# Two-layer trunk with pooling, spatial-gate and stick-breaking attention mixers

A Trainium2 kernel in Tile, and a series of changes to it. Each change is traced through the code, then its result is given.

The kernel holds the time-reversed activations transposed, in two column halves of 512 tokens, and runs each product with a weight matrix on TensorE as three F32R matmuls over high and low parts. In each layer, projections for later head pairs are traced as fill steps between 32 attention units; `sticks` makes the weights with sigmoids and a product scan, and `attend` transposes them and multiplies by the values. The pooling and gating mixers, the output projection and a squared-ReLU MLP in eight groups of four up tiles follow. The `w_in`, `w_out` and `w_up` tiles stream through the list `ready`, and each of these loads passes a two-slot `raw` tag and two-slot `wh` and `wl` tags; `w_down` loads share `raw`. Slots per tag and the tracked reads and writes of each tile order the engines.

## The reference

~~~python
import jax, jax.numpy as jnp
from jax import lax
import numpy as np
D_MODEL = 1024
BATCH = 1
SEQ = 1024
DEPTH = 2
MIX_WIDTH = D_MODEL
POOL_WIDTH = D_MODEL // 4
SG_WIDTH = D_MODEL // 4
SB_WIDTH = D_MODEL // 2
POOL_WINDOWS = (2, 4, 8, 16)
N_POOL_GROUPS = len(POOL_WINDOWS)
POOL_GW = POOL_WIDTH // N_POOL_GROUPS
CHUNK = 128
SG_HEADS = 4
SG_HD = SG_WIDTH // SG_HEADS
SB_HD = 64
SB_HEADS = SB_WIDTH // SB_HD
Q_BLOCK = 128
IN_COLS = POOL_WIDTH + 2 * SG_WIDTH + 3 * SB_WIDTH
D_FF = 4 * D_MODEL
EPS = 1e-6
kernel_name = "hybrid_pool_sgmlp_stickbreak_block"
def rms_norm(x, g):
    xf = x.astype(jnp.float32)
    y = xf * lax.rsqrt(jnp.mean(xf * xf, axis=-1, keepdims=True) + EPS)
    return (y * g.astype(jnp.float32)).astype(x.dtype)
def pool_mixer(h, w_grp, scale):
    B, S, _ = h.shape
    hf = h.astype(jnp.float32)
    cs = jnp.cumsum(hf, axis=1)
    t = jnp.arange(S)
    pooled = []
    for gi, w in enumerate(POOL_WINDOWS):
        c = cs[..., gi * POOL_GW:(gi + 1) * POOL_GW]
        lag = jnp.pad(c, ((0, 0), (w, 0), (0, 0)))[:, :S]
        cnt = jnp.minimum(t + 1, w).astype(jnp.float32)[None, :, None]
        pooled.append((c - lag) / cnt)
    d = (jnp.concatenate(pooled, axis=-1) - hf).astype(h.dtype)
    d = d.reshape(B, S, N_POOL_GROUPS, POOL_GW)
    y = jnp.einsum('bsgc,gcd->bsgd', d, w_grp).reshape(B, S, POOL_WIDTH)
    return y * scale
def spatial_gate(z, g_norm, w_s, b_s):
    B, S, _ = z.shape
    u, v = z[..., :SG_WIDTH], z[..., SG_WIDTH:]
    v = rms_norm(v, g_norm)
    v = v.reshape(B, S // CHUNK, CHUNK, SG_HEADS, SG_HD)
    mask = jnp.tril(jnp.ones((CHUNK, CHUNK), dtype=w_s.dtype))
    sv = jnp.einsum('hts,bnshc->bnthc', w_s * mask, v)
    sv = sv + b_s.T[None, None, :, :, None]
    return u * sv.reshape(B, S, SG_WIDTH)
def stick_breaking_attention(q, k, v):
    B, S, _ = q.shape
    nb = S // Q_BLOCK
    q = q.reshape(B, S, SB_HEADS, SB_HD).transpose(0, 2, 1, 3)
    k = k.reshape(B, S, SB_HEADS, SB_HD).transpose(0, 2, 1, 3)
    v = v.reshape(B, S, SB_HEADS, SB_HD).transpose(0, 2, 1, 3)
    qb = q.reshape(B, SB_HEADS, nb, Q_BLOCK, SB_HD).transpose(2, 0, 1, 3, 4)
    inv_sqrt_d = 1.0 / np.sqrt(SB_HD).astype(np.float32)
    tk = jnp.arange(S)
    def block(args):
        i, qi = args
        z = jnp.einsum('bhqd,bhkd->bhqk', qi, k).astype(jnp.float32) * inv_sqrt_d
        tq = i * Q_BLOCK + jnp.arange(Q_BLOCK)
        causal = (tk[None, :] < tq[:, None])[None, None]
        log_beta = jax.nn.log_sigmoid(z)
        log_1m = jnp.where(causal, jax.nn.log_sigmoid(-z), 0.0)
        after = lax.cumsum(log_1m, axis=3, reverse=True) - log_1m
        a = jnp.where(causal, jnp.exp(log_beta + after), 0.0)
        return jnp.einsum('bhqk,bhkd->bhqd', a.astype(v.dtype), v)
    out = lax.map(block, (jnp.arange(nb), qb))
    return out.transpose(1, 0, 3, 2, 4).reshape(B, S, SB_WIDTH)
def setup_inputs(seed: int = 0) -> dict:
    key = jax.random.key(seed)
    ks = jax.random.split(key, 16)
    f32 = jnp.float32
    nrm = lambda k, shape, s: jax.random.normal(k, shape, f32) * s
    return {
        "x": jax.random.normal(ks[0], (BATCH, SEQ, D_MODEL), f32),
        "norm1": 1.0 + nrm(ks[1], (DEPTH, D_MODEL), 0.02),
        "w_in": nrm(ks[2], (DEPTH, D_MODEL, IN_COLS), D_MODEL ** -0.5),
        "pool_w": nrm(ks[3], (DEPTH, N_POOL_GROUPS, POOL_GW, POOL_GW), POOL_GW ** -0.5),
        "pool_scale": 1.0 + nrm(ks[4], (DEPTH, POOL_WIDTH), 0.02),
        "sg_norm": 1.0 + nrm(ks[5], (DEPTH, SG_WIDTH), 0.02),
        "sg_w": nrm(ks[6], (DEPTH, SG_HEADS, CHUNK, CHUNK), 0.5 * CHUNK ** -0.5),
        "sg_b": 1.0 + nrm(ks[7], (DEPTH, SG_HEADS, CHUNK), 0.1),
        "w_out": nrm(ks[8], (DEPTH, MIX_WIDTH, D_MODEL), MIX_WIDTH ** -0.5),
        "norm2": 1.0 + nrm(ks[9], (DEPTH, D_MODEL), 0.02),
        "w_up": nrm(ks[10], (DEPTH, D_MODEL, D_FF), D_MODEL ** -0.5),
        "w_down": nrm(ks[11], (DEPTH, D_FF, D_MODEL), 0.5 * D_FF ** -0.5),
        "final_norm": 1.0 + nrm(ks[12], (D_MODEL,), 0.02),
    }
def reference(x, norm1, w_in, pool_w, pool_scale, sg_norm, sg_w, sg_b, w_out, norm2, w_up, w_down, final_norm):
    c1 = POOL_WIDTH
    c2 = c1 + 2 * SG_WIDTH
    c3 = c2 + SB_WIDTH
    c4 = c3 + SB_WIDTH
    for l in range(DEPTH):
        h = rms_norm(x, norm1[l])
        proj = h @ w_in[l]
        a_in, b_in = proj[..., :c1], proj[..., c1:c2]
        q, k, v = proj[..., c2:c3], proj[..., c3:c4], proj[..., c4:]
        ya = pool_mixer(a_in, pool_w[l], pool_scale[l])
        yb = spatial_gate(jax.nn.gelu(b_in), sg_norm[l], sg_w[l], sg_b[l])
        yc = stick_breaking_attention(q, k, v)
        x = x + jnp.concatenate([ya, yb, yc], axis=-1) @ w_out[l]
        h = rms_norm(x, norm2[l])
        x = x + jnp.square(jax.nn.relu(h @ w_up[l])) @ w_down[l]
    return rms_norm(x, final_norm)
_drawn_inputs = setup_inputs
def setup_inputs(seed=0):
    import zlib
    import numpy as np
    out = dict(_drawn_inputs(seed))
    spreads = {}
    factors = {'norm1': 3.154, 'pool_scale': 6.15, 'sg_norm': 8.0, 'norm2': 4.087, 'final_norm': 2.892}
    for name, (base, spread) in spreads.items():
        noise = np.random.default_rng([zlib.crc32(name.encode()), seed]).standard_normal(out[name].shape)
        drawn = base * np.exp(spread * noise) if base else spread * noise
        out[name] = __import__('jax').numpy.asarray(drawn.astype(out[name].dtype))
    for name, factor in factors.items():
        out[name] = (out[name] * factor).astype(out[name].dtype)
    return out
~~~

## The kernel

This version passes the check below.

~~~python
import concourse.bass as bass
import concourse.tile as tile
from concourse import mybir
from concourse.masks import make_identity
F32 = mybir.dt.float32
F32R = mybir.dt.float32r
AF = mybir.ActivationFunctionType
ALU = mybir.AluOpType
PSUM = bass.MemoryType.PSUM
P = 128
S = 1024
D = 1024
KT = D // P
CH = 512
NB = S // P
DEPTH = 2
NFT = 32
GRP = 4
NS = 4
NA = 8
NBIG = 4
BLK = (15, 11, 7, 3)
def SCHED(fill, spread, vs, p0, v_steps, qk_steps):
    fill[0] = p0 + vs[0:4]
    fill[2] = vs[4:6]
    fill[3] = vs[6:8]
    spread(qk_steps(1), 4, 8)
    spread(qk_steps(2), 8, 16)
    vs = v_steps(1)
    fill[15] += vs[0:2]
    fill[16] = vs[2:4]
    spread(vs[4:8], 17, 20)
    spread(qk_steps(3), 19, 24)
MULS = "p"
EPS = 1e-6
WINDOWS = ((2, 4), (8, 16))
PADW = 16
GELU_A = 0.044715
GELU_B = 1.5957691216057308
ISQ = 0.125
C_N1 = 0
C_N2 = C_N1 + DEPTH * KT
C_NF = C_N2 + DEPTH * KT
C_PS = C_NF + KT
C_IC = C_PS + DEPTH * 2
C_END = C_IC + 2 * PADW
def trunk_kernel(tc, xT, w_in, w_out, w_up, w_down, pool_w, sgw, sgb, sgn, cst, outT):
    nc = tc.nc
    per = tc.alloc_tile_pool(name="per", bufs=1) if False else None
    from contextlib import ExitStack
    with ExitStack() as ctx:
        per = ctx.enter_context(tc.tile_pool(name="per", bufs=1))
        pps = ctx.enter_context(tc.tile_pool(name="pps", bufs=1, space=PSUM))
        ident = per.tile([P, P], F32, name="ident")
        make_identity(nc, ident)
        ones = per.tile([P, 2], F32, name="ones")
        nc.vector.memset(ones, 1.0)
        mhalf = per.tile([P, 4], F32, name="mhalf")
        nc.vector.memset(mhalf, -0.5)
        cs = per.tile([P, C_END], F32, name="cs")
        nc.sync.dma_start(cs, cst)
        uid = [0]
        def nm(s):
            uid[0] += 1
            return f"{s}_{uid[0]}"
        def t512(tag, bufs, dt=F32, pool=None):
            return (pool or per).tile([P, CH], dt, tag=tag, name=nm(tag), bufs=bufs)
        def tmp():
            return t512("tmp", 4)
        def psj():
            return pps.tile([P, CH], F32, tag="pj", name=nm("pj"), bufs=2)
        MUL = tuple({"p": nc.gpsimd, "v": nc.vector}[e] for e in MULS)
        misc = [None]
        def psm():
            return misc[0]()
        xh, xl, rbc, rst = {}, {}, {}, {}
        acc = {}
        def split(hi, lo, src):
            nc.scalar.copy(hi, src)
            nc.vector.tensor_sub(lo, src, hi.bitcast(F32))
        def put_x(k, c, src, gain):
            g = cs[:, gain + k : gain + k + 1]
            h = t512("xh", 16, F32R)
            nc.scalar.activation(h, src, AF.Copy, scale=g)
            lo = t512("xl", 16, F32R)
            nc.vector.scalar_tensor_tensor(
                out=lo, in0=src, scalar=g, in1=h.bitcast(F32), op0=ALU.mult, op1=ALU.subtract
            )
            xh[k, c], xl[k, c] = h, lo
        def add_sq(k, c, src, two=None):
            if k == 0:
                acc[c] = []
            new = len(acc[c]) <= int(two is not None)
            if new:
                acc[c].append(t512("th", 2, F32, two) if acc[c] else t512("rbc", 3))
            a = acc[c][k % len(acc[c])]
            sq = a if new else tmp()
            if two is None or k % 2:
                nc.scalar.activation(sq, src, AF.Square)
            else:
                nc.gpsimd.tensor_mul(sq, src, src)
            if not new:
                (nc.vector if two is not None and k % 2 else nc.gpsimd).tensor_add(a, a, sq)
        def rms(c):
            ps = psm()
            n = len(acc[c])
            for b in range(4):
                for i, a in enumerate(acc[c]):
                    nc.tensor.matmul(
                        ps[:, 2 * b : 2 * b + 2], a[:, b * P : (b + 1) * P], ones, start=i == 0, stop=i == n - 1
                    )
            r = per.tile([P, 4], F32, tag="rst", name=nm("rst"), bufs=4)
            nc.vector.tensor_scalar(
                out=r, in0=ps[:, 0:8].rearrange("p (b two) -> p b two", two=2)[:, :, 0],
                scalar1=1.0 / D, scalar2=EPS, op0=ALU.mult, op1=ALU.add,
            )
            nc.gpsimd.tensor_tensor(out=r, in0=r, in1=mhalf, op=ALU.pow)
            pb = psm()
            for b in range(4):
                nc.tensor.matmul(pb[:, b * P : (b + 1) * P], r[:, b : b + 1].broadcast_to([P, P]), ident, start=True, stop=True)
            bc = t512("rbc", 3)
            nc.scalar.copy(bc, pb)
            rst[c], rbc[c] = r, bc
        def load_w(src, pool=None, tag="w", bufs=2):
            raw = per.tile([P, D], F32, tag="raw", name=nm("raw"), bufs=2)
            nc.sync.dma_start(raw, src)
            pool = pool or per
            h = pool.tile([P, D], F32R, tag=tag + "h", name=nm(tag + "h"), bufs=bufs)
            lo = pool.tile([P, D], F32R, tag=tag + "l", name=nm(tag + "l"), bufs=bufs)
            split(h, lo, raw)
            return h, lo
        def mm3(ps, wx, first, last):
            n = len(wx)
            for i, ((ah, al), (bh, bl)) in enumerate(wx):
                nc.tensor.matmul(ps, ah, bh, start=first and i == 0, stop=False)
                nc.tensor.matmul(ps, ah, bl, start=False, stop=False)
                nc.tensor.matmul(ps, al, bh, start=False, stop=last and i == n - 1)
        def proj(w, c):
            ps = psj()
            mm3(
                ps,
                [((w[0][:, k * P : (k + 1) * P], w[1][:, k * P : (k + 1) * P]), (xh[k, c], xl[k, c])) for k in range(KT)],
                True, True,
            )
            return ps
        def proj_tok(w2, c, o, out):
            for k in range(KT):
                xs_ = tuple(t[k, c][:, o * P : (o + 1) * P] for t in (xh, xl))
                ws_ = tuple(t[:, (k % 4) * 256 : (k % 4 + 1) * 256] for t in w2[k // 4])
                mm3(out, [(xs_, ws_)], k == 0, k == KT - 1)
        def tok_steps(w2, start, evac):
            bank = []
            def step(c, o):
                if o == 0:
                    start(c)
                if o % 2 == 0:
                    bank.append(psj())
                out = bank[-1][:, (o % 2) * 256 : (o % 2) * 256 + 256]
                proj_tok(w2, c, o, out)
                evac(c, o, out)
                if (c, o) == (0, 3):
                    prefetch()
            return [lambda c=c, o=o: step(c, o) for c in (1, 0) for o in range(4)]
        xd = ctx.enter_context(tc.tile_pool(name="xd", bufs=1, space=bass.MemoryType.DRAM))
        xres = {}
        for k in range(KT):
            for c in (1, 0):
                xres[0, k, c] = xT[k * P : (k + 1) * P, c * CH : (c + 1) * CH]
                xres[1, k, c] = xd.tile([P, CH], F32, tag=f"xd{k}{c}", name=f"xd_{k}_{c}")
        order = []
        for l in range(DEPTH):
            order += [w_in[l, i] for i in (4, 0, 12, 13, 5, 1, 6, 2, 14, 15, 7, 3, 8, 9, 16, 17, 10, 11)]
            order += [w_out[l, i] for i in (4, 5, 6, 7, 0, 1, 2, 3)]
            order += [w_up[l, i] for i in range(NFT)]
        ready = []
        def prefetch():
            if order:
                ready.append(load_w(order.pop(0)))
        def next_w(ahead=True):
            if not ready:
                prefetch()
            w = ready.pop(0)
            if ahead:
                prefetch()
            return w
        def next_two():
            return [next_w(False), next_w(False)]
        for l in range(DEPTH):
            yp = tc.tile_pool(name=f"yp{l}", bufs=1, side="right", reuse_waits="tile")
            yp_ = yp.__enter__()
            yatt = {}
            arp = tc.tile_pool(name=f"ar{l}", bufs=1, side="right", reuse_waits="tile")
            ar = arp.__enter__()
            with (
                tc.tile_pool(name=f"at{l}", bufs=1, reuse_waits="tile") as at,
                tc.tile_pool(name=f"ap{l}", bufs=1, space=PSUM, reuse_waits="tile") as ap,
            ):
                misc[0] = lambda: ap.tile([P, CH], F32, tag="z", name=nm("z"), bufs=3)
                v2, kx, qh, ql = {}, {}, {}, {}
                HI = (slice(0, 64), slice(64, 128))
                LO = (slice(64, 128), slice(0, 64))
                def v_steps(hf):
                    w2 = []
                    def start(c):
                        if not w2:
                            w2.extend(next_two())
                        for pr in (2 * hf, 2 * hf + 1):
                            v2[pr, c] = (at if pr == 3 else ar).tile(
                                [P, 4, 2, P], F32R, tag=("v0", "v1", "v0", "v3")[pr], name=nm("v"), bufs=2
                            )
                    def evac(c, o, ps):
                        for i in range(2):
                            t = v2[2 * hf + i, c]
                            p3 = ps[:, i * P : (i + 1) * P].rearrange("p (h d) -> p h d", h=2)
                            sc = rst[c][:, o : o + 1]
                            nc.scalar.activation(t[:, o, :, 0:64], p3, AF.Copy, scale=sc)
                            nc.vector.scalar_tensor_tensor(
                                out=t[:, o, :, 64:128], in0=p3, scalar=sc,
                                in1=t[:, o, :, 0:64].bitcast(F32), op0=ALU.mult, op1=ALU.subtract,
                            )
                    return tok_steps(w2, start, evac)
                def k_evac(pr, c, ps):
                    t = tmp()
                    nc.vector.tensor_mul(t, ps, rbc[c])
                    for h in range(2):
                        kt = t512(f"kx{pr % 2}", 4, F32R, at if pr % 2 else ar)
                        nc.scalar.copy(kt[HI[h]], t[HI[h]])
                        nc.vector.tensor_sub(kt[LO[h]], t[HI[h]], kt[HI[h]].bitcast(F32))
                        kx[pr, h, c] = kt
                def q_evac(pr, c, ps):
                    t = tmp()
                    nc.vector.tensor_mul(t, ps, rbc[c])
                    qlo = t512("ql", 2, F32R, at)
                    for h in range(2):
                        qt = t512("qh", 4, F32R, at)
                        nc.scalar.copy(qt[HI[h]], t[HI[h]])
                        nc.gpsimd.tensor_scalar(
                            out=qt[LO[h]], in0=t[HI[h]], scalar1=1.0, scalar2=0.0, op0=ALU.mult, op1=ALU.add
                        )
                        nc.vector.tensor_sub(qlo[HI[h]], t[HI[h]], qt[HI[h]].bitcast(F32))
                        qh[pr, h, c] = qt
                    ql[pr, c] = qlo
                def qk_steps(pr):
                    w = []
                    def step(c, evac, new):
                        if new:
                            w.append(next_w())
                        evac(pr, c, proj(w[-1], c))
                    return [
                        lambda c=c, evac=evac: step(c, evac, c == 1) for evac in (k_evac, q_evac) for c in (1, 0)
                    ]
                def sticks(pr, h, i):
                    c, o = divmod(i, 4)
                    qs = slice(o * P, (o + 1) * P)
                    prev, res = None, {}
                    for kc in ((0, 1) if c == 0 else (1,)):
                        lo = o * P if kc == c else 0
                        w = CH - lo
                        z = ap.tile([P, CH], F32, tag="z", name=nm("z"), bufs=3)
                        kt = kx[pr, h, kc]
                        nc.tensor.matmul(z[:, 0:w], qh[pr, h, c][:, qs], kt[:, lo:CH], start=True, stop=False)
                        nc.tensor.matmul(z[:, 0:w], ql[pr, c][HI[h], qs], kt[HI[h], lo:CH], start=False, stop=True)
                        s = t512("s", NS, F32, at)
                        a = t512("a", NA, F32, at)
                        nc.scalar.activation(s[:, lo:CH], z[:, 0:w], AF.Sigmoid, scale=-ISQ)
                        nc.scalar.activation(a[:, lo:CH], z[:, 0:w], AF.Sigmoid, scale=ISQ)
                        if prev is None:
                            for t, fill in ((s, 1.0), (a, 0.0)):
                                nc.gpsimd.affine_select(
                                    out=t[:, lo : lo + P], in_=t[:, lo : lo + P], pattern=[[1, P]],
                                    compare_op=ALU.is_gt, fill=fill, base=0, channel_multiplier=-1,
                                )
                        else:
                            nc.gpsimd.tensor_mul(a[:, 0:1], a[:, 0:1], prev[:, CH - 1 : CH])
                        sl = s[:, lo:CH]
                        nc.vector.tensor_tensor_scan(
                            sl, sl, sl, 1.0 if prev is None else prev[:, CH - 1 : CH], ALU.mult, ALU.bypass
                        )
                        eng = MUL[turn[0] % len(MUL)]
                        turn[0] += 1
                        eng.tensor_mul(a[:, lo + 1 : CH], a[:, lo + 1 : CH], s[:, lo : CH - 1])
                        prev = s
                        res[kc] = a
                    return res
                def attend(pr, c, j, h, aw):
                    po = ap.tile([P, CH], F32, tag="av", name=nm("av"), bufs=1)
                    kbs = [2 * j + 1, 2 * j] + list(range(2 * j + 2, NB))
                    for u in range(0, len(kbs), 2):
                        pt = ap.tile([P, CH], F32, tag="t", name=nm("t"), bufs=2)
                        wd, spans = 0, []
                        for kb in kbs[u : u + 2]:
                            b0 = wd
                            for qq in range(2):
                                if kb < 2 * j + qq:
                                    continue
                                kc, ko = divmod(kb, 4)
                                nc.tensor.transpose(pt[:, wd : wd + P], aw[qq][kc][:, ko * P : (ko + 1) * P], ident)
                                wd += P
                            spans.append((kb, b0, wd))
                        th = t512("th", 2, F32R, at)
                        nc.scalar.copy(th[:, 0:wd], pt[:, 0:wd])
                        tl = t512("tl", 2, F32R, at)
                        nc.vector.tensor_sub(tl[:, 0:wd], pt[:, 0:wd], th[:, 0:wd].bitcast(F32))
                        for kb, b0, b1 in spans:
                            vv = v2[pr, kb // 4][:, kb % 4, h, :]
                            out = po[:, 0 : b1 - b0]
                            nc.tensor.matmul(out, vv, th[:, b0:b1], start=kb == kbs[0], stop=False)
                            nc.tensor.matmul(out, vv, tl[:, b0:b1], start=False, stop=kb == kbs[-1])
                    if (pr, c) not in yatt:
                        yatt[pr, c] = t512("y", 8, F32, yp_)
                    ysl = slice((j % 2) * 256, (j % 2) * 256 + 256)
                    yt = at.tile([P, 256], F32, tag="yt", name=nm("yt"), bufs=2)
                    nc.scalar.copy(yt[HI[h]], po[LO[h], 0:256])
                    nc.vector.tensor_add(yatt[pr, c][HI[h], ysl], po[HI[h], 0:256], yt[HI[h]])
                turn = [0]
                xs = {}
                def load_x(c, ks):
                    for k in ks:
                        xs[k, c] = t512(*(("a", NA) if len(xs) % 12 < 8 else ("s", NS)), F32, at)
                        nc.sync.dma_start(xs[k, c], xres[0, k, c])
                def use_x(c):
                    for k in range(KT):
                        put_x(k, c, xs[k, c], C_N1)
                    for k in range(KT):
                        add_sq(k, c, xs[k, c], at)
                if l == 0:
                    load_x(1, range(1))
                    prefetch()
                    load_x(1, range(1, 4))
                    prefetch()
                    load_x(1, range(4, 8))
                    use_x(1)
                    load_x(0, range(8))
                wkq = next_two()
                pkq = [psj(), psj()]
                for k in range(KT):
                    for w, ps in zip(wkq, pkq):
                        mm3(ps, [(tuple(t[:, k * P : (k + 1) * P] for t in w), (xh[k, 1], xl[k, 1]))], k == 0, k == KT - 1)
                rms(1)
                if l == 0:
                    use_x(0)
                rms(0)
                k_evac(0, 1, pkq[0])
                q_evac(0, 1, pkq[1])
                units = [(pr, c, j, h) for pr in range(4) for c, j in ((1, 3), (1, 2), (0, 1), (0, 0)) for h in range(2)]
                fill = {}
                def spread(steps, lo, hi):
                    cost = [BLK[units[n][2]] for n in range(lo, hi)]
                    done, tot = 0, 0
                    for n in range(lo, hi):
                        tot += cost[n - lo]
                        upto = -(-len(steps) * tot // sum(cost))
                        fill.setdefault(n, []).extend(steps[done:upto])
                        done = upto
                vs = v_steps(0)
                def p0_step(i):
                    (k_evac, q_evac)[i](0, 0, proj(wkq[i], 0))
                    prefetch()
                p0 = [lambda: p0_step(0), lambda: p0_step(1)]
                SCHED(fill, spread, vs, p0, v_steps, qk_steps)
                pend = None
                for n, (pr, c, j, h) in enumerate(units):
                    aw = [sticks(pr, h, 2 * j + e) for e in range(2)]
                    if pend is not None:
                        attend(*pend)
                    for f in fill.get(n, ()):
                        f()
                    pend = (pr, c, j, h, aw)
                attend(*pend)
            arp.__exit__(None, None, None)
            pop = tc.tile_pool(name=f"po{l}", bufs=1, space=PSUM, reuse_waits="tile")
            pop_ = pop.__enter__()
            def pso():
                return pop_.tile([P, CH], F32, tag="po", name=nm("po"), bufs=4)
            def psg():
                return pop_.tile([P, CH], F32, tag="pg", name=nm("pg"), bufs=2)
            misc[0] = psg
            gq = tc.tile_pool(name=f"gq{l}", bufs=1, side="right", reuse_waits="tile")
            gq_ = gq.__enter__()
            yq = tc.tile_pool(name=f"yq{l}", bufs=1, side="right", reuse_waits="tile")
            yq_ = yq.__enter__()
            yh, yl = {}, {}
            def split_y(half):
                for k in range(4):
                    for c in (1, 0):
                        if half == 1:
                            src = yatt[k, c]
                        elif k < 2:
                            src = pa[k][:, c * CH : (c + 1) * CH]
                        else:
                            src = xu[k - 2, c]
                        h, lo = t512("yh", 8, F32R, yq_), t512("yl", 8, F32R, yq_)
                        split(h, lo, src)
                        yh[4 * half + k, c], yl[4 * half + k, c] = h, lo
            def out_proj(half, evac):
                for mp in range(4):
                    w = next_w()
                    for me in range(2):
                        m = 2 * mp + me
                        for c in (1, 0):
                            ps = pso()
                            mm3(
                                ps,
                                [
                                    (
                                        tuple(t[:, (me * 4 + k) * P : (me * 4 + k + 1) * P] for t in w),
                                        (yh[4 * half + k, c], yl[4 * half + k, c]),
                                    )
                                    for k in range(4)
                                ],
                                True, True,
                            )
                            evac(m, c, ps)
            x1 = {}
            def first(m, c, ps):
                xr = tmp()
                nc.sync.dma_start(xr, xres[l, m, c])
                x1[m, c] = t512("xh", 16)
                nc.vector.tensor_add(x1[m, c], ps, xr)
            with tc.tile_pool(name=f"mx{l}", bufs=1, reuse_waits="tile") as mx:
                def big(dt=F32):
                    return mx.tile([P, S + PADW], dt, tag="big", name=nm("big"), bufs=NBIG)
                pa, xg, xu = [], {}, {}
                for i in range(2):
                    w = next_w()
                    a = gq_.tile([P, S + PADW], F32, tag="pa", name=nm("pa"), bufs=2)
                    nc.vector.memset(a[:, S : S + PADW], 0.0)
                    for c in (1, 0):
                        ps = proj(w, c)
                        nc.vector.tensor_mul(a[:, c * CH : (c + 1) * CH], ps, rbc[c])
                    pa.append(a)
                w2 = []
                def gstart(c):
                    if not w2:
                        w2.extend(next_two())
                    xg[c] = gq_.tile([P, S], F32, tag="xg", name=nm("xg"), bufs=2)
                def gevac(c, o, ps):
                    nc.scalar.activation(xg[c][:, o * 256 : (o + 1) * 256], ps, AF.Copy, scale=rst[c][:, o : o + 1])
                for f in tok_steps(w2, gstart, gevac):
                    f()
                for pr in range(2):
                    w = next_w()
                    for c in (1, 0):
                        ps = proj(w, c)
                        xu[pr, c] = t512("xu", 4, F32, gq_)
                        nc.vector.tensor_mul(xu[pr, c], ps, rbc[c])
                pw = tmp()[:, 0:256].rearrange("p (i d) -> p i d", i=2)
                nc.gpsimd.memset(pw, 0.0)
                for g in range(4):
                    r = slice((g % 2) * 64, (g % 2) * 64 + 64)
                    nc.sync.dma_start(pw[r, g // 2, r], pool_w[l, g])
                pwh = mx.tile([P, 2, P], F32R, name="pwh")
                nc.scalar.copy(pwh, pw)
                pwl = mx.tile([P, 2, P], F32R, name="pwl")
                nc.vector.tensor_sub(pwl, pw, pwh.bitcast(F32))
                for i in range(2):
                    a = pa[i]
                    cur, ln, wdw = a, S + PADW, 1
                    sums = {}
                    while wdw < WINDOWS[i][1]:
                        rows = slice(64, 128) if 2 * wdw == WINDOWS[i][1] else slice(0, 128)
                        nx = big()
                        ln -= wdw
                        nc.gpsimd.tensor_add(nx[rows, 0:ln], cur[rows, 0:ln], cur[rows, wdw : wdw + ln])
                        cur = nx
                        wdw *= 2
                        sums[wdw] = cur
                    E0 = S - PADW
                    for e in range(2):
                        rows = slice(64 * e, 64 * e + 64)
                        win = WINDOWS[i][e]
                        sm = sums[win]
                        ic = cs[rows, C_IC + i * PADW : C_IC + (i + 1) * PADW]
                        nc.vector.tensor_mul(sm[rows, E0:S], sm[rows, E0:S], ic)
                        nc.vector.tensor_sub(a[rows, E0:S], sm[rows, E0:S], a[rows, E0:S])
                        nc.vector.scalar_tensor_tensor(
                            out=a[rows, 0:E0], in0=sm[rows, 0:E0], scalar=1.0 / win, in1=a[rows, 0:E0],
                            op0=ALU.mult, op1=ALU.subtract,
                        )
                    dh = big(F32R)
                    nc.scalar.copy(dh[:, 0:S], a[:, 0:S])
                    dl = big(F32R)
                    nc.vector.tensor_sub(dl[:, 0:S], a[:, 0:S], dh[:, 0:S].bitcast(F32))
                    psc = cs[:, C_PS + 2 * l + i : C_PS + 2 * l + i + 1]
                    for c in (1, 0):
                        csl = slice(c * CH, (c + 1) * CH)
                        ps = psg()
                        mm3(ps, [((pwh[:, i, :], pwl[:, i, :]), (dh[:, csl], dl[:, csl]))], True, True)
                        nc.scalar.activation(a[:, csl], ps, AF.Copy, scale=psc)
                sw = tmp().rearrange("p (h t) -> p h t", h=4)
                nc.sync.dma_start(sw, sgw[l])
                nc.gpsimd.affine_select(
                    out=sw, in_=sw, pattern=[[0, 4], [-1, P]], compare_op=ALU.is_ge, fill=0.0,
                    base=0, channel_multiplier=1,
                )
                swh = mx.tile([P, 4, P], F32R, name="swh")
                nc.scalar.copy(swh, sw)
                swl = mx.tile([P, 4, P], F32R, name="swl")
                nc.vector.tensor_sub(swl, sw, swh.bitcast(F32))
                sb = mx.tile([P, 2, P], F32, name="sb")
                nc.sync.dma_start(sb, sgb[l])
                gn = mx.tile([P, 256], F32, name="gn")
                nc.sync.dma_start(gn, sgn[l].partition_broadcast(P))
                def gelu(dst, src, t):
                    nc.gpsimd.tensor_mul(t, src, src)
                    nc.gpsimd.tensor_scalar(out=t, in0=t, scalar1=GELU_A, scalar2=1.0, op0=ALU.mult, op1=ALU.add)
                    nc.gpsimd.tensor_mul(t, t, src)
                    nc.scalar.activation(t, t, AF.Sigmoid, scale=GELU_B)
                    nc.vector.tensor_mul(dst, src, t)
                for c in (1, 0):
                    x = xg[c]
                    t = big()[:, 0:S]
                    gelu(x, x, t)
                    ss = mx.tile([P, 4], F32, tag="ss", name=nm("ss"), bufs=2)
                    for o in range(4):
                        nc.scalar.activation(
                            t[:, o * 256 : (o + 1) * 256], x[:, o * 256 : (o + 1) * 256], AF.Square,
                            accum_out=ss[:, o : o + 1],
                        )
                    nc.vector.tensor_scalar(out=ss, in0=ss, scalar1=1.0 / 256, scalar2=EPS, op0=ALU.mult, op1=ALU.add)
                    nc.gpsimd.tensor_tensor(out=ss, in0=ss, in1=mhalf, op=ALU.pow)
                    for o in range(4):
                        sl = slice(o * 256, (o + 1) * 256)
                        nc.vector.scalar_tensor_tensor(
                            out=x[:, sl], in0=x[:, sl], scalar=ss[:, o : o + 1], in1=gn, op0=ALU.mult, op1=ALU.mult
                        )
                    vh = big(F32R)
                    nc.scalar.copy(vh[:, 0:S], x)
                    vl = big(F32R)
                    nc.vector.tensor_sub(vl[:, 0:S], x, vh[:, 0:S].bitcast(F32))
                    for pr in range(2):
                        u = xu[pr, c]
                        gelu(u, u, t512("gt", 3, F32, mx))
                        g = t512("gt", 3, F32, mx)
                        for b2 in range(2):
                            ps = psg()
                            for e in range(2):
                                o = 2 * b2 + e
                                vs = slice(o * 256 + pr * P, o * 256 + pr * P + P)
                                rhs = tuple(
                                    w_[:, 2 * pr : 2 * pr + 2, :].rearrange("p h t -> p (h t)") for w_ in (swh, swl)
                                )
                                mm3(ps[:, 256 * e : 256 * e + 256], [((vh[:, vs], vl[:, vs]), rhs)], True, True)
                            p4 = ps.rearrange("p (b h t) -> p b h t", b=2, h=2)
                            for h in range(2):
                                rows = slice(64 * h, 64 * h + 64)
                                nc.vector.tensor_add(
                                    g[rows, 256 * b2 : 256 * b2 + 256].rearrange("p (b t) -> p b t", b=2),
                                    p4[rows, :, h, :],
                                    sb[rows, pr, :].unsqueeze(1).broadcast_to([64, 2, P]),
                                )
                        nc.gpsimd.tensor_mul(u, u, g)
                split_y(1)
                out_proj(1, first)
            xap = tc.tile_pool(name=f"xa{l}", bufs=1, reuse_waits="tile")
            xap_ = xap.__enter__()
            xa = {}
            def second(m, c, ps):
                xa[m, c] = t512("xa", 16, F32, xap_)
                nc.vector.tensor_add(xa[m, c], ps, x1[m, c])
                put_x(m, c, xa[m, c], C_N2 + l * KT)
                add_sq(m, c, xa[m, c])
            split_y(0)
            out_proj(0, second)
            yq.__exit__(None, None, None)
            gq.__exit__(None, None, None)
            yp.__exit__(None, None, None)
            misc[0] = psg
            with tc.tile_pool(name=f"ml{l}", bufs=1, reuse_waits="tile") as ml:
                for c in (1, 0):
                    rms(c)
                for g in range(NFT // GRP):
                    last = g == NFT // GRP - 1
                    ah, al = {}, {}
                    for f in range(GRP):
                        w = next_w()
                        for c in (1, 0):
                            ps = proj(w, c)
                            r = tmp()
                            nc.vector.scalar_tensor_tensor(
                                out=r, in0=ps, scalar=0.0, in1=rbc[c], op0=ALU.max, op1=ALU.mult
                            )
                            h = t512("ah", 8, F32R, ml)
                            nc.scalar.activation(h, r, AF.Square)
                            nc.gpsimd.tensor_mul(r, r, r)
                            lo = t512("al", 8, F32R, ml)
                            nc.vector.tensor_sub(lo, r, h.bitcast(F32))
                            ah[f, c], al[f, c] = h, lo
                    wd = [load_w(w_down[l, g * GRP + f], ml, "d", 4) for f in range(GRP)]
                    mcs = [(m, c) for m in range(KT) for c in (1, 0)]
                    if last and l == DEPTH - 1:
                        mcs = [(m, c) for c in (1, 0) for m in range(KT)]
                    for m, c in mcs:
                        ps = pso()
                        msl = slice(m * P, (m + 1) * P)
                        mm3(
                            ps,
                            [((wd[f][0][:, msl], wd[f][1][:, msl]), (ah[f, c], al[f, c])) for f in range(GRP)],
                            True, True,
                        )
                        nc.vector.tensor_add(xa[m, c], ps, xa[m, c])
                        if last:
                            if l < DEPTH - 1:
                                put_x(m, c, xa[m, c], C_N1 + (l + 1) * KT)
                                nc.sync.dma_start(xres[l + 1, m, c], xa[m, c])
                            add_sq(m, c, xa[m, c])
                            if l == DEPTH - 1 and m == KT - 1:
                                rms(c)
                                for k in range(KT):
                                    o = tmp()
                                    nc.vector.scalar_tensor_tensor(
                                        out=o, in0=xa[k, c], scalar=cs[:, C_NF + k : C_NF + k + 1], in1=rbc[c],
                                        op0=ALU.mult, op1=ALU.mult,
                                    )
                                    nc.sync.dma_start(outT[k * P : (k + 1) * P, c * CH : (c + 1) * CH], o)
            xap.__exit__(None, None, None)
            pop.__exit__(None, None, None)
def _layout(i):
    import numpy as np
    f = lambda a: np.ascontiguousarray(a)
    x = i["x"]
    w_in = i["w_in"]
    L = w_in.shape[0]
    def mtiles(w):
        r, c = w.shape[1:]
        return w.reshape(L, r // P, P, c // P, P).transpose(0, 3, 2, 1, 4).reshape(L, c // P, P, r)
    def vtiles(w):
        c = w.shape[2]
        return w.reshape(L, 2, 4, P, c // 256, 256).transpose(0, 4, 1, 3, 2, 5).reshape(L, c // 128, P, 1024)
    out = {}
    out["xT"] = f(x[0, ::-1].T)
    out["w_in"] = f(np.concatenate([
        mtiles(w_in[:, :, 768:1280]),
        mtiles(w_in[:, :, 1280:1792]),
        mtiles(w_in[:, :, 0:256]),
        mtiles(w_in[:, :, 256:512]),
        vtiles(w_in[:, :, 1792:2304]),
        vtiles(w_in[:, :, 512:768]),
    ], axis=1))
    wo = i["w_out"].reshape(L, 2, 4, P, 4, 2, P)
    out["w_out"] = f(wo.transpose(0, 1, 4, 3, 5, 2, 6).reshape(L, 8, P, 1024))
    out["w_up"] = f(mtiles(i["w_up"]))
    out["w_down"] = f(i["w_down"].reshape(L, NFT, P, D))
    out["pool_w"] = f(i["pool_w"])
    out["sgw"] = f(i["sg_w"][:, :, ::-1, ::-1].transpose(0, 3, 1, 2))
    sgb = i["sg_b"][:, :, ::-1].reshape(L, 2, 2, 1, P)
    out["sgb"] = f(np.broadcast_to(sgb, (L, 2, 2, 64, P)).transpose(0, 2, 3, 1, 4).reshape(L, P, 2, P))
    out["sgn"] = f(i["sg_norm"])
    col = lambda a: a.reshape(-1, P).T
    ic = np.empty((P, 2, PADW), np.float32)
    t = np.arange(PADW)[::-1] + 1
    for a in range(2):
        for e in range(2):
            ic[64 * e : 64 * e + 64, a] = 1.0 / np.minimum(t, WINDOWS[a][e])
    out["cst"] = f(np.concatenate([
        col(i["norm1"]), col(i["norm2"]), col(i["final_norm"]), col(i["pool_scale"]), ic.reshape(P, -1),
    ], axis=1))
    return out
def kernel(**inputs):
    import numpy as np
    import concourse.bacc as bacc
    from concourse.bass_utils import run_bass_kernel_spmd
    arrs = _layout({k: np.asarray(v) for k, v in inputs.items()})
    nc = bacc.Bacc("TRN2", target_bir_lowering=False, num_devices=1)
    arrays, args = {}, []
    for name, a in arrs.items():
        arrays[f"in_{name}"] = a
        args.append(nc.dram_tensor(f"in_{name}", a.shape, mybir.dt.from_np(a.dtype), kind="ExternalInput").ap())
    args.append(nc.dram_tensor("out_T", (D, S), F32, kind="ExternalOutput").ap())
    with tile.TileContext(nc, schedule_with_timeline_sim=True) as tc:
        trunk_kernel(tc, *args)
    r = run_bass_kernel_spmd(nc, [arrays], core_ids=[0])
    return r.results[0]["out_T"].T[::-1][None].copy()
~~~

## The check

Each version is built for the chip and then run in the instruction-level simulator with its race detector on. The run must end, and the outputs must be finite and agree with the reference within bounds. A version can fail by a data race (a PSUM bank conflict among them), a semaphore race, a deadlock, NaN or inf, wrong values, a read of memory that it has not written, or a refusal by the build. The simulator fills memory that was never written with NaN and refuses most reads of bytes that still belong to an earlier tile. Tile gives a tile its slot at its first write; tiles of one tag take their slots in the order in which the code first writes them, while other ready work may be reordered; a deadlock over slots is found when the kernel is built.

## Change 1, to the kernel above

~~~diff
--- before.py
+++ after.py
@@ -169,7 +169,7 @@
                 xres[1, k, c] = xd.tile([P, CH], F32, tag=f"xd{k}{c}", name=f"xd_{k}_{c}")
         order = []
         for l in range(DEPTH):
-            order += [w_in[l, i] for i in (4, 0, 12, 13, 5, 1, 6, 2, 14, 15, 7, 3, 8, 9, 16, 17, 10, 11)]
+            order += [w_in[l, i] for i in (4, 0, 12, 13, 5, 1, 14, 15, 6, 2, 7, 3, 8, 9, 16, 17, 10, 11)]
             order += [w_out[l, i] for i in (4, 5, 6, 7, 0, 1, 2, 3)]
             order += [w_up[l, i] for i in range(NFT)]
         ready = []
~~~

The change reorders `order` so that `w_in` tiles 14 and 15 are loaded ahead of tiles 6 and 2, and leaves `SCHED` as it was. Two things are to be checked: whether each `next_w` and `next_two` call, in the order `SCHED` traces `qk_steps(2)` and `v_steps(1)`, pops the tile its step expects, and whether the two-slot `wh` and `wl` tags still free up in load order.

`prefetch` appends `load_w(order.pop(0))` to `ready`, and `next_w` returns `ready.pop(0)`, so weights leave in load order. `wkq`, `v_steps(0)` and `qk_steps(1)` pop the first six: 4, 0, 12, 13, 5, 1. `spread(qk_steps(2), 8, 16)` puts its two `next_w` calls in `fill[8]` and `fill[13]`, while `v_steps(1)` starts in `fill[15]`. Entries seven and eight, now 14 and 15, therefore go to pair 2's `k_evac` and `q_evac`, and 6 and 2 go to `w2`.

Slots go by position and not by content. Every tile is [128, 1024], and loads, pops and readers stand at unchanged places, so `wh` and `wl` still free up in load order and the build has nothing to refuse.

The contents decide. Tile 14 holds value weights from `vtiles`, four row blocks of 256 columns, yet `proj` reads `k * P : (k + 1) * P` as row block k of key weights. Pair 2 gets false keys and queries, and pairs 2 and 3 get false values. Four of eight heads in `yatt` are wrong in both layers, and `w_out` spreads this over the output.

Verdict: it gives wrong values.

Result: the version gave wrong values.

~~~text
output 0 (1, 1024, 1024): relative error 2.861e-01 (under 2e-2 is asked for); farthest at (0, 539, 10): 0.8141162395477295 for -4.0523834228515625
~~~

## Change 2, to the kernel above

~~~diff
--- before.py
+++ after.py
@@ -25,13 +25,9 @@
     fill[2] = vs[4:6]
     fill[3] = vs[6:8]
     spread(qk_steps(1), 4, 8)
-    spread(qk_steps(2), 8, 16)
-    vs = v_steps(1)
-    fill[15] += vs[0:2]
-    fill[16] = vs[2:4]
-    spread(vs[4:8], 17, 20)
-    spread(qk_steps(3), 19, 24)
-MULS = "p"
+    spread(v_steps(1) + qk_steps(2), 8, 16)
+    spread(qk_steps(3), 16, 24)
+MULS = "pv"
 EPS = 1e-6
 WINDOWS = ((2, 4), (8, 16))
 PADW = 16
@@ -158,8 +154,6 @@
                 out = bank[-1][:, (o % 2) * 256 : (o % 2) * 256 + 256]
                 proj_tok(w2, c, o, out)
                 evac(c, o, out)
-                if (c, o) == (0, 3):
-                    prefetch()
             return [lambda c=c, o=o: step(c, o) for c in (1, 0) for o in range(4)]
         xd = ctx.enter_context(tc.tile_pool(name="xd", bufs=1, space=bass.MemoryType.DRAM))
         xres = {}
@@ -169,22 +163,19 @@
                 xres[1, k, c] = xd.tile([P, CH], F32, tag=f"xd{k}{c}", name=f"xd_{k}_{c}")
         order = []
         for l in range(DEPTH):
-            order += [w_in[l, i] for i in (4, 0, 12, 13, 5, 1, 6, 2, 14, 15, 7, 3, 8, 9, 16, 17, 10, 11)]
+            order += [w_in[l, i] for i in (4, 0, 12, 13, 5, 1, 14, 15, 6, 2, 7, 3, 8, 9, 16, 17, 10, 11)]
             order += [w_out[l, i] for i in (4, 5, 6, 7, 0, 1, 2, 3)]
             order += [w_up[l, i] for i in range(NFT)]
         ready = []
         def prefetch():
             if order:
                 ready.append(load_w(order.pop(0)))
-        def next_w(ahead=True):
+        def next_w():
             if not ready:
                 prefetch()
             w = ready.pop(0)
-            if ahead:
-                prefetch()
+            prefetch()
             return w
-        def next_two():
-            return [next_w(False), next_w(False)]
         for l in range(DEPTH):
             yp = tc.tile_pool(name=f"yp{l}", bufs=1, side="right", reuse_waits="tile")
             yp_ = yp.__enter__()
@@ -203,7 +194,7 @@
                     w2 = []
                     def start(c):
                         if not w2:
-                            w2.extend(next_two())
+                            w2.extend((next_w(), next_w()))
                         for pr in (2 * hf, 2 * hf + 1):
                             v2[pr, c] = (at if pr == 3 else ar).tile(
                                 [P, 4, 2, P], F32R, tag=("v0", "v1", "v0", "v3")[pr], name=nm("v"), bufs=2
@@ -331,7 +322,7 @@
                     load_x(1, range(4, 8))
                     use_x(1)
                     load_x(0, range(8))
-                wkq = next_two()
+                wkq = [ready.pop(0) if ready else next_w() for _ in range(2)]
                 pkq = [psj(), psj()]
                 for k in range(KT):
                     for w, ps in zip(wkq, pkq):
@@ -353,10 +344,10 @@
                         fill.setdefault(n, []).extend(steps[done:upto])
                         done = upto
                 vs = v_steps(0)
-                def p0_step(i):
-                    (k_evac, q_evac)[i](0, 0, proj(wkq[i], 0))
-                    prefetch()
-                p0 = [lambda: p0_step(0), lambda: p0_step(1)]
+                p0 = [
+                    lambda: k_evac(0, 0, proj(wkq[0], 0)),
+                    lambda: q_evac(0, 0, proj(wkq[1], 0)),
+                ]
                 SCHED(fill, spread, vs, p0, v_steps, qk_steps)
                 pend = None
                 for n, (pr, c, j, h) in enumerate(units):
@@ -375,8 +366,6 @@
             def psg():
                 return pop_.tile([P, CH], F32, tag="pg", name=nm("pg"), bufs=2)
             misc[0] = psg
-            gq = tc.tile_pool(name=f"gq{l}", bufs=1, side="right", reuse_waits="tile")
-            gq_ = gq.__enter__()
             yq = tc.tile_pool(name=f"yq{l}", bufs=1, side="right", reuse_waits="tile")
             yq_ = yq.__enter__()
             yh, yl = {}, {}
@@ -423,7 +412,7 @@
                 pa, xg, xu = [], {}, {}
                 for i in range(2):
                     w = next_w()
-                    a = gq_.tile([P, S + PADW], F32, tag="pa", name=nm("pa"), bufs=2)
+                    a = yq_.tile([P, S + PADW], F32, tag="pa", name=nm("pa"), bufs=2)
                     nc.vector.memset(a[:, S : S + PADW], 0.0)
                     for c in (1, 0):
                         ps = proj(w, c)
@@ -432,8 +421,8 @@
                 w2 = []
                 def gstart(c):
                     if not w2:
-                        w2.extend(next_two())
-                    xg[c] = gq_.tile([P, S], F32, tag="xg", name=nm("xg"), bufs=2)
+                        w2.extend((next_w(), next_w()))
+                    xg[c] = yq_.tile([P, S], F32, tag="xg", name=nm("xg"), bufs=2)
                 def gevac(c, o, ps):
                     nc.scalar.activation(xg[c][:, o * 256 : (o + 1) * 256], ps, AF.Copy, scale=rst[c][:, o : o + 1])
                 for f in tok_steps(w2, gstart, gevac):
@@ -442,7 +431,7 @@
                     w = next_w()
                     for c in (1, 0):
                         ps = proj(w, c)
-                        xu[pr, c] = t512("xu", 4, F32, gq_)
+                        xu[pr, c] = t512("xu", 4, F32, yq_)
                         nc.vector.tensor_mul(xu[pr, c], ps, rbc[c])
                 pw = tmp()[:, 0:256].rearrange("p (i d) -> p i d", i=2)
                 nc.gpsimd.memset(pw, 0.0)
@@ -563,7 +552,6 @@
             split_y(0)
             out_proj(0, second)
             yq.__exit__(None, None, None)
-            gq.__exit__(None, None, None)
             yp.__exit__(None, None, None)
             misc[0] = psg
             with tc.tile_pool(name=f"ml{l}", bufs=1, reuse_waits="tile") as ml:
@@ -667,7 +655,7 @@
         arrays[f"in_{name}"] = a
         args.append(nc.dram_tensor(f"in_{name}", a.shape, mybir.dt.from_np(a.dtype), kind="ExternalInput").ap())
     args.append(nc.dram_tensor("out_T", (D, S), F32, kind="ExternalOutput").ap())
-    with tile.TileContext(nc, schedule_with_timeline_sim=True) as tc:
+    with tile.TileContext(nc) as tc:
         trunk_kernel(tc, *args)
     r = run_bass_kernel_spmd(nc, [arrays], core_ids=[0])
     return r.results[0]["out_T"].T[::-1][None].copy()
~~~

The change traces `v_steps(1)` before `qk_steps(2)`, reorders `order`, makes every `next_w` prefetch, alternates `MULS`, folds `gq` into `yq` and drops the timeline scheduler. Two things are to be checked: whether the weights popped from `ready` match their steps and a load prefetched inside `start` can wait for its `wh` slot without blocking that slot's readers, and whether `v0` is refilled only after pair 0's last `attend`.

`order` reads 4, 0, 12, 13, 5, 1, 14, 15, 6, 2, 7, 3. `wkq` takes 4 and 0, `v_steps(0)` 12 and 13, `qk_steps(1)` 5 and 1; `v_steps(1) + qk_steps(2)` then takes 14 and 15 before 6 and 2. The second `next_w` in `start` traces the load of 5, whose split waits for a `wh` slot until the eighth step has read 12. Those steps use 12, 13, `pj` banks, value tiles and the earlier `xh`, `xl` and `rst`, so they may be scheduled past the waiting split. Tiles 12 and 13 get the slots of `wkq`, whose last readers, both `p0` steps, stand ahead of `vs[0:4]` and need nothing loaded later.

Twelve steps over a cost of 72 put the first in `fill[8]`. Iteration 8 calls `attend` for unit 7, pair 0's last, ahead of its fills. The two `v0` slots are released after those reads, which need no `pj` bank. `spread` now puts `q_evac(3, 0)` in `fill[22]`, ahead of unit 23's `sticks`; its `qh` and `ql` writes wait for those reads, which need nothing that it writes.

The `gq` tiles keep their counts inside `yq`, which also opens before the mixers and closes after `out_proj(0, second)`. `MULS` only picks the engine for one product.

Verdict: it passes the check.

Result: the version passed the check.

## Change 3, to the kernel above

~~~diff
--- before.py
+++ after.py
@@ -32,6 +32,8 @@
     spread(vs[4:8], 17, 20)
     spread(qk_steps(3), 19, 24)
 MULS = "p"
+TAIL = ((1, 0, 512), (0, 0, 256), (0, 256, 256))
+OUT_POOL = (2, 5, 6)
 EPS = 1e-6
 WINDOWS = ((2, 4), (8, 16))
 PADW = 16
@@ -57,6 +59,8 @@
         nc.vector.memset(ones, 1.0)
         mhalf = per.tile([P, 4], F32, name="mhalf")
         nc.vector.memset(mhalf, -0.5)
+        warm = per.tile([P, 2], F32, name="warm")
+        nc.scalar.activation(warm, ones, AF.Sigmoid)
         cs = per.tile([P, C_END], F32, name="cs")
         nc.sync.dma_start(cs, cst)
         uid = [0]
@@ -101,26 +105,35 @@
                 nc.gpsimd.tensor_mul(sq, src, src)
             if not new:
                 (nc.vector if two is not None and k % 2 else nc.gpsimd).tensor_add(a, a, sq)
-        def rms(c):
+        def rms_col(c):
+            rst[c] = inv_rms([[a[:, b * P : (b + 1) * P] for a in acc[c]] for b in range(4)])
+        def inv_rms(blocks):
             ps = psm()
-            n = len(acc[c])
-            for b in range(4):
-                for i, a in enumerate(acc[c]):
-                    nc.tensor.matmul(
-                        ps[:, 2 * b : 2 * b + 2], a[:, b * P : (b + 1) * P], ones, start=i == 0, stop=i == n - 1
-                    )
+            n = len(blocks)
+            for b, parts in enumerate(blocks):
+                for i, a in enumerate(parts):
+                    nc.tensor.matmul(ps[:, 2 * b : 2 * b + 2], a, ones, start=i == 0, stop=i == len(parts) - 1)
             r = per.tile([P, 4], F32, tag="rst", name=nm("rst"), bufs=4)
             nc.vector.tensor_scalar(
-                out=r, in0=ps[:, 0:8].rearrange("p (b two) -> p b two", two=2)[:, :, 0],
+                out=r[:, 0:n], in0=ps[:, 0 : 2 * n].rearrange("p (b two) -> p b two", two=2)[:, :, 0],
                 scalar1=1.0 / D, scalar2=EPS, op0=ALU.mult, op1=ALU.add,
             )
-            nc.gpsimd.tensor_tensor(out=r, in0=r, in1=mhalf, op=ALU.pow)
+            nc.gpsimd.tensor_tensor(out=r[:, 0:n], in0=r[:, 0:n], in1=mhalf[:, 0:n], op=ALU.pow)
+            return r
+        def rms_row(c):
+            rbc[c] = bcast(rst[c], 4)
+        def bcast(r, n):
             pb = psm()
-            for b in range(4):
+            for b in range(n):
                 nc.tensor.matmul(pb[:, b * P : (b + 1) * P], r[:, b : b + 1].broadcast_to([P, P]), ident, start=True, stop=True)
             bc = t512("rbc", 3)
-            nc.scalar.copy(bc, pb)
-            rst[c], rbc[c] = r, bc
+            nc.scalar.copy(bc[:, 0 : n * P], pb[:, 0 : n * P])
+            return bc
+        def rms(*cs_):
+            for c in cs_:
+                rms_col(c)
+            for c in cs_:
+                rms_row(c)
         def load_w(src, pool=None, tag="w", bufs=2):
             raw = per.tile([P, D], F32, tag="raw", name=nm("raw"), bufs=2)
             nc.sync.dma_start(raw, src)
@@ -135,8 +148,8 @@
                 nc.tensor.matmul(ps, ah, bh, start=first and i == 0, stop=False)
                 nc.tensor.matmul(ps, ah, bl, start=False, stop=False)
                 nc.tensor.matmul(ps, al, bh, start=False, stop=last and i == n - 1)
-        def proj(w, c):
-            ps = psj()
+        def proj(w, c, bank=None):
+            ps = (bank or psj)()
             mm3(
                 ps,
                 [((w[0][:, k * P : (k + 1) * P], w[1][:, k * P : (k + 1) * P]), (xh[k, c], xl[k, c])) for k in range(KT)],
@@ -195,7 +208,7 @@
                 tc.tile_pool(name=f"at{l}", bufs=1, reuse_waits="tile") as at,
                 tc.tile_pool(name=f"ap{l}", bufs=1, space=PSUM, reuse_waits="tile") as ap,
             ):
-                misc[0] = lambda: ap.tile([P, CH], F32, tag="z", name=nm("z"), bufs=3)
+                misc[0] = lambda: ap.tile([P, CH], F32, tag="t", name=nm("t"), bufs=2)
                 v2, kx, qh, ql = {}, {}, {}, {}
                 HI = (slice(0, 64), slice(64, 128))
                 LO = (slice(64, 128), slice(0, 64))
@@ -332,14 +345,16 @@
                     use_x(1)
                     load_x(0, range(8))
                 wkq = next_two()
-                pkq = [psj(), psj()]
+                pkq = [ap.tile([P, CH], F32, tag="z", name=nm("z"), bufs=3) for _ in range(2)]
                 for k in range(KT):
                     for w, ps in zip(wkq, pkq):
                         mm3(ps, [(tuple(t[:, k * P : (k + 1) * P] for t in w), (xh[k, 1], xl[k, 1]))], k == 0, k == KT - 1)
-                rms(1)
                 if l == 0:
+                    rms(1)
                     use_x(0)
-                rms(0)
+                    rms(0)
+                else:
+                    rms(1, 0)
                 k_evac(0, 1, pkq[0])
                 q_evac(0, 1, pkq[1])
                 units = [(pr, c, j, h) for pr in range(4) for c, j in ((1, 3), (1, 2), (0, 1), (0, 0)) for h in range(2)]
@@ -566,9 +581,28 @@
             gq.__exit__(None, None, None)
             yp.__exit__(None, None, None)
             misc[0] = psg
+            def finish(c, t, n, parts):
+                nb = n // P
+                bc = bcast(inv_rms([[a[:, b * P : (b + 1) * P] for a in parts] for b in range(nb)]), nb)[:, 0:n]
+                per_dma = CH // n
+                for k0 in range(0, KT, per_dma):
+                    o = t512("xh", 16)
+                    for e in range(per_dma):
+                        k = k0 + e
+                        x = xa[k, c][:, t : t + n]
+                        oe = o[:, e * n : (e + 1) * n]
+                        g = cs[:, C_NF + k : C_NF + k + 1]
+                        if k % 8 in OUT_POOL:
+                            nc.gpsimd.tensor_scalar(out=oe, in0=x, scalar1=g, scalar2=0.0, op0=ALU.mult, op1=ALU.add)
+                            nc.gpsimd.tensor_mul(oe, oe, bc)
+                        else:
+                            nc.vector.scalar_tensor_tensor(out=oe, in0=x, scalar=g, in1=bc, op0=ALU.mult, op1=ALU.mult)
+                    dst = outT[k0 * P : (k0 + per_dma) * P, c * CH + t : c * CH + t + n]
+                    (nc.sync, nc.scalar)[k0 // per_dma % 2].dma_start(
+                        dst.rearrange("(k p) t -> p k t", p=P), o.rearrange("p (k t) -> p k t", k=per_dma)
+                    )
             with tc.tile_pool(name=f"ml{l}", bufs=1, reuse_waits="tile") as ml:
-                for c in (1, 0):
-                    rms(c)
+                rms(1, 0)
                 for g in range(NFT // GRP):
                     last = g == NFT // GRP - 1
                     ah, al = {}, {}
~~~

The change splits `rms` into column and row parts, moves `misc` to tag `t` and `pkq` to tag `z`, and adds `warm`, a `bank` argument and an uncalled `finish`. Two things are to be checked: whether the `z` slots held by `pkq` are released without needing any later `z` tile, and whether `rms(1, 0)` finds slots in `rbc` and `pg` or `t` with both `rms_col` calls first.

`pkq` takes two of the three `z` slots. Its readers are `k_evac(0, 1, pkq[0])` and `q_evac(0, 1, pkq[1])`, each a `tensor_mul` with `rbc[1]`. That row comes from `acc` through `rms`, whose banks now carry tag `t`; no step on the way asks for a `z` tile. Both slots therefore return without any later `z` tile, and the first `sticks` matmul has to wait for that `k_evac` anyway.

`rms(1, 0)` writes two column sums and then two rows. `t` and `pg` have two slots each: the slot for half 1's row bank comes free with the `tensor_scalar` that reads half 1's `ps`, and that for half 0's with half 0's, both traced earlier. `rst` has four slots. `rbc` has three: `acc[1]`, `acc[0]` and one row whose last reader stands in the stage before. `rms_row(1)` takes that row's slot, and `rms_row(0)` takes the slot of `acc[1]`, last read in `rms_col(1)`.

`warm` reads `ones` after its memset, `bank` defaults to `psj`, and `finish` is never called.

Verdict: it passes the check.

Result: the version passed the check.

## Change 4, on top of change 3

~~~diff
--- before.py
+++ after.py
@@ -349,12 +349,10 @@
                 for k in range(KT):
                     for w, ps in zip(wkq, pkq):
                         mm3(ps, [(tuple(t[:, k * P : (k + 1) * P] for t in w), (xh[k, 1], xl[k, 1]))], k == 0, k == KT - 1)
+                rms(1)
                 if l == 0:
-                    rms(1)
                     use_x(0)
-                    rms(0)
-                else:
-                    rms(1, 0)
+                rms(0)
                 k_evac(0, 1, pkq[0])
                 q_evac(0, 1, pkq[1])
                 units = [(pr, c, j, h) for pr in range(4) for c, j in ((1, 3), (1, 2), (0, 1), (0, 0)) for h in range(2)]
@@ -609,7 +607,7 @@
                     for f in range(GRP):
                         w = next_w()
                         for c in (1, 0):
-                            ps = proj(w, c)
+                            ps = proj(w, c, pso if (g, f) == (0, 1) else None)
                             r = tmp()
                             nc.vector.scalar_tensor_tensor(
                                 out=r, in0=ps, scalar=0.0, in1=rbc[c], op0=ALU.max, op1=ALU.mult
@@ -621,32 +619,34 @@
                             nc.vector.tensor_sub(lo, r, h.bitcast(F32))
                             ah[f, c], al[f, c] = h, lo
                     wd = [load_w(w_down[l, g * GRP + f], ml, "d", 4) for f in range(GRP)]
-                    mcs = [(m, c) for m in range(KT) for c in (1, 0)]
                     if last and l == DEPTH - 1:
-                        mcs = [(m, c) for c in (1, 0) for m in range(KT)]
-                    for m, c in mcs:
-                        ps = pso()
+                        mcs = [(m, c, t, n) for c, t, n in TAIL for m in range(KT)]
+                    else:
+                        mcs = [(m, c, 0, CH) for m in range(KT) for c in (1, 0)]
+                    for m, c, t, n in mcs:
+                        ps = pso()[:, 0:n]
                         msl = slice(m * P, (m + 1) * P)
+                        ts = slice(t, t + n)
                         mm3(
                             ps,
-                            [((wd[f][0][:, msl], wd[f][1][:, msl]), (ah[f, c], al[f, c])) for f in range(GRP)],
+                            [((wd[f][0][:, msl], wd[f][1][:, msl]), (ah[f, c][:, ts], al[f, c][:, ts])) for f in range(GRP)],
                             True, True,
                         )
-                        nc.vector.tensor_add(xa[m, c], ps, xa[m, c])
-                        if last:
-                            if l < DEPTH - 1:
-                                put_x(m, c, xa[m, c], C_N1 + (l + 1) * KT)
-                                nc.sync.dma_start(xres[l + 1, m, c], xa[m, c])
-                            add_sq(m, c, xa[m, c])
-                            if l == DEPTH - 1 and m == KT - 1:
-                                rms(c)
-                                for k in range(KT):
-                                    o = tmp()
-                                    nc.vector.scalar_tensor_tensor(
-                                        out=o, in0=xa[k, c], scalar=cs[:, C_NF + k : C_NF + k + 1], in1=rbc[c],
-                                        op0=ALU.mult, op1=ALU.mult,
-                                    )
-                                    nc.sync.dma_start(outT[k * P : (k + 1) * P, c * CH : (c + 1) * CH], o)
+                        x = xa[m, c][:, ts]
+                        nc.vector.tensor_add(x, ps, x)
+                        if last and l < DEPTH - 1:
+                            put_x(m, c, x, C_N1 + (l + 1) * KT)
+                            nc.sync.dma_start(xres[l + 1, m, c], x)
+                            add_sq(m, c, x)
+                        elif last:
+                            sq = t512("xl", 16, F32)[:, 0:n]
+                            nc.scalar.activation(sq, x, AF.Square)
+                            if m == 0:
+                                sums = sq
+                            elif m < KT - 1:
+                                nc.gpsimd.tensor_add(sums, sums, sq)
+                            else:
+                                finish(c, t, n, (sums, sq))
             xap.__exit__(None, None, None)
             pop.__exit__(None, None, None)
 def _layout(i):
~~~

The change runs the last down-projection over the `TAIL` column spans, ends each with `finish`, gives one `proj` pair `pso` banks and calls `rms` per half again. Two things are to be checked: whether `sums`, `sq` and the paired output DMAs cover every row and column of `outT` exactly once, and whether `sq` and `o` take `xl` and `xh` slots whose `proj` reads are over.

`TAIL` gives columns 512 to 1023, 0 to 255 and 256 to 511, each over eight `m`. `sums` collects the squares of `m` = 0 to 6, and `sq` holds `m` = 7; `inv_rms` accumulates both parts, so all 1024 rows count once. With `n` = 512, `finish` issues eight DMAs of 128 rows; with `n` = 256, four of 256 rows, per span. The 16 DMAs cover `outT` exactly once. The Trainium skill, on the page "DMA: Bandwidth & Descriptors", takes an SBUF partition from dim 0 alone; `o.rearrange` keeps `p` first, and both halves of `o` are written.

The 16 slots of `xl` and of `xh` hold the MLP inputs, last read by the `proj` calls of group 7, which wait on no tail tile. The 16 `o` tiles take one old `xh` slot each. Of 24 `sq` tiles, the last eight can reuse the first span's slots, free once its additions and `inv_rms` have read them.

`rms(1)` then `rms(0)` cycles two `t` slots, each read before reuse. The `pso` pair takes two of four `po` banks.

Verdict: it passes the check.

Result: the version passed the check.

## Change 5, on top of change 2

~~~diff
--- before.py
+++ after.py
@@ -21,7 +21,8 @@
 NBIG = 4
 BLK = (15, 11, 7, 3)
 def SCHED(fill, spread, vs, p0, v_steps, qk_steps):
-    fill[0] = p0 + vs[0:4]
+    fill[0] = p0[0:1] + vs[0:4]
+    fill[1] = p0[1:2]
     fill[2] = vs[4:6]
     fill[3] = vs[6:8]
     spread(qk_steps(1), 4, 8)
~~~

The change moves the second `p0` step, the projection and `q_evac` for pair 0 and `c` = 0, from `fill[0]` to `fill[1]`, behind `vs[0:4]`. Two things are to be checked: whether the `wh`/`wl` slot of `wkq[1]` and the `pj` banks can be released in the new order without waiting on each other, and whether `qh[0, h, 0]` and `ql[0, 0]` are written before `sticks` reads them.

Tag `wh` has two slots, and `wkq` fills both: tile 4 in `wkq[0]`, tile 0 in `wkq[1]`. `p0[0]` is the last reader of `wkq[0]`, so tile 12 gets that slot. Tile 13 needs the slot of `wkq[1]`, whose last reader, `proj(wkq[1], 0)`, now stands in `fill[1]`, behind `vs[0:4]`.

Those four steps use two `pj` banks, one for `o` = 0 and 1, one for 2 and 3. `proj_tok` runs k = 0 to 3 from tile 12, so both banks get their first write, and k = 4 to 7 from tile 13, so neither reaches `evac`. Tag `pj` has two slots, and its tiles are first written in code order, so `proj(wkq[1], 0)` cannot overtake. The circle closes: tile 13 waits for `wkq[1]`, that projection waits for a `pj` slot, and both `pj` slots wait for tile 13.

`qh[0, h, 0]` and `ql[0, 0]` are traced in good order, since `sticks` first reads them in unit 4, after `fill[1]`. The circle alone stops the build.

Verdict: it deadlocks.

Result: the version deadlocked.

~~~text
DeadlockException: Deadlock detected!
Tile wh_102_428 (needed by I-430, InstTensorCopy from kernel.py::76) is waiting for a slot of tag 'wh' of pool 'per' (bufs=2); all of that tag's slots are held by wh_99_422, wh_9_118.
Tile pj_123_597 (needed by I-598, InstMatmult from kernel.py::132) is waiting for a slot of tag 'pj' of pool 'pps' (bufs=2); all of that tag's slots are held by pj_109_440, pj_110_497.
Tile raw_177_921 (needed by I-922, InstDMACopy from kernel.py::123) is waiting for a slot of tag 'raw' of pool 'per' (bufs=2); all of that tag's slots are held by raw_101_426, raw_104_432.
Tile th_150_765 (needed by I-766, InstTensorCopy from kernel.py::293) is waiting for a slot of tag 'th' of pool 'at0' (bufs=2); all of that tag's slots are held by th_119_585, th_136_664.
[cut]
~~~

## Change 6, on top of change 2

~~~diff
--- before.py
+++ after.py
@@ -17,7 +17,7 @@
 NFT = 32
 GRP = 4
 NS = 4
-NA = 8
+NA = 7
 NBIG = 4
 BLK = (15, 11, 7, 3)
 def SCHED(fill, spread, vs, p0, v_steps, qk_steps):
@@ -154,6 +154,8 @@
                 out = bank[-1][:, (o % 2) * 256 : (o % 2) * 256 + 256]
                 proj_tok(w2, c, o, out)
                 evac(c, o, out)
+                if (c, o) == (0, 3):
+                    prefetch()
             return [lambda c=c, o=o: step(c, o) for c in (1, 0) for o in range(4)]
         xd = ctx.enter_context(tc.tile_pool(name="xd", bufs=1, space=bass.MemoryType.DRAM))
         xres = {}
@@ -307,7 +309,7 @@
                 xs = {}
                 def load_x(c, ks):
                     for k in ks:
-                        xs[k, c] = t512(*(("a", NA) if len(xs) % 12 < 8 else ("s", NS)), F32, at)
+                        xs[k, c] = t512(*(("a", NA) if len(xs) % 11 < 7 else ("s", NS)), F32, at)
                         nc.sync.dma_start(xs[k, c], xres[0, k, c])
                 def use_x(c):
                     for k in range(KT):
@@ -352,10 +354,10 @@
                 pend = None
                 for n, (pr, c, j, h) in enumerate(units):
                     aw = [sticks(pr, h, 2 * j + e) for e in range(2)]
+                    for f in fill.get(n, ()):
+                        f()
                     if pend is not None:
                         attend(*pend)
-                    for f in fill.get(n, ()):
-                        f()
                     pend = (pr, c, j, h, aw)
                 attend(*pend)
             arp.__exit__(None, None, None)
~~~

The change sets `NA` to 7, adds a `prefetch` at the end of each `tok_steps` run and traces the fills before `attend`. Two things are to be checked: whether seven `a` slots serve `sticks` while the pending `attend` still holds its tiles, and whether the entries accumulating in `ready` leave a `raw` slot for every `w_down` load that later weights' readers depend on.

A unit with `c` = 1 makes two `a` tiles and one with `c` = 0 makes four, so a pending and a current unit can want eight of seven slots. The eighth waits for `attend(*pend)`, which reads finished tiles, uses `t`, `th`, `tl`, `av` and `yt`, and needs nothing of the current unit. In `fill[8]` the refill of `v0` waits for that `attend` too, holding a `pj` bank, which `attend` does not use. This place holds.

`next_w` pops one entry and loads one, so the three `tok_steps` runs of layer 0 raise `ready` from one entry to four. In groups 0 to 6 these are up-projection tiles, whose `proj` inputs exist. In group 7 of layer 0 they are layer 1's 4, 0, 12 and 13. Tiles 4 and 0 hold both `wh` slots; 12 and 13 hold both `raw` slots while they wait for `wh`. The load of `wd[0]` finds no `raw` slot.

Tiles 4 and 0 are read against layer 1's `xh` and `xl`, which `put_x` writes after group 7's down-projection, which reads `wd[0]`. The circle is closed.

Verdict: it deadlocks.

Result: the version deadlocked.

~~~text
DeadlockException: Deadlock detected!
Tile wh_1606_8988 (needed by I-8990, InstTensorCopy from kernel.py::75) is waiting for a slot of tag 'wh' of pool 'per' (bufs=2); all of that tag's slots are held by wh_1584_8848, wh_1595_8918.
Tile raw_1627_9126 (needed by I-9127, InstDMACopy from kernel.py::122) is waiting for a slot of tag 'raw' of pool 'per' (bufs=2); all of that tag's slots are held by raw_1605_8986, raw_1616_9056.
If the tiles on a line above must be live at the same time, raise bufs= for their tag or give some of them another tag.
  line 660, in kernel: with tile.TileContext(nc) as tc:
~~~
